# A change to a kernel

A Trainium2 kernel in raw Bass. Each change is traced through the code before it is run; then its result is given, and at the end why.

## The inputs

From the reference program:

~~~python
D_MODEL = 2048
BATCH = 1
SEQ = 256
DEPTH = 1
MLA_HEADS = 8
MLA_Q_RANK = 768
MLA_KV_RANK = 512
MLA_NOPE = 128
MLA_ROPE = 64
MLA_V = 128
ROPE_THETA = 10000.0
Q_BLOCK = 128
NSA_HEADS = 8
NSA_GROUPS = 2
NSA_HPG = NSA_HEADS // NSA_GROUPS
NSA_DK = 192
NSA_DV = 128
CMP_LEN = 32
CMP_STRIDE = 16
CMP_HIDDEN = 256
SLC_LEN = 64
SLC_TOPN = 16
WINDOW = 512
N_BRANCH = 3
NSA_Q_BLOCK = 64
REL_BUCKETS = 32
REL_MAX_DIST = 128
D_FF = 5632
EPS = 1e-6
MIX_WIDTH = MLA_HEADS * MLA_V + NSA_HEADS * NSA_DV
IN_SPLITS = (
    MLA_Q_RANK,
    MLA_KV_RANK,
    MLA_ROPE,
    NSA_HEADS * NSA_DK,
    N_BRANCH * NSA_GROUPS * NSA_DK,
    N_BRANCH * NSA_GROUPS * NSA_DV,
    NSA_HEADS * N_BRANCH,
)
D_IN = sum(IN_SPLITS)
kernel_name = 'hybrid_mla_nsa_macaron_adaln'
_drawn_inputs = setup_inputs
def setup_inputs(seed: int = 0) -> dict:
    key = jax.random.key(seed)
    keys = iter(jax.random.split(key, 40))
    L, D = DEPTH, D_MODEL
    def nrm(shape, s=1.0):
        return jax.random.normal(next(keys), shape, jnp.float32) * s
    def w(shape, fan_in, s=1.0):
        return nrm(shape, s * fan_in ** -0.5)
    def gain(shape):
        return 1.0 + nrm(shape, 0.02)
    return {
        'x': nrm((BATCH, SEQ, D)),
        'c': nrm((BATCH, D)),
        'w_ada': w((L, D, 9 * D), D, 0.5),
        'b_ada': nrm((L, 9 * D), 0.02),
        'norm_ffn1': gain((L, D)),
        'w1_gate': w((L, D, D_FF), D),
        'w1_up': w((L, D, D_FF), D),
        'w1_down': w((L, D_FF, D), D_FF),
        'norm_mix': gain((L, D)),
        'w_in': w((L, D, D_IN), D),
        'mla_q_norm': gain((L, MLA_Q_RANK)),
        'w_uq': w((L, MLA_Q_RANK, MLA_HEADS * (MLA_NOPE + MLA_ROPE)), MLA_Q_RANK),
        'mla_kv_norm': gain((L, MLA_KV_RANK)),
        'w_ukv': w((L, MLA_KV_RANK, MLA_HEADS * (MLA_NOPE + MLA_V)), MLA_KV_RANK),
        'pe_cmp_k': nrm((L, CMP_LEN, NSA_DK), 0.1),
        'w_cmp_k1': w((L, CMP_LEN * NSA_DK, CMP_HIDDEN), CMP_LEN * NSA_DK),
        'w_cmp_k2': w((L, CMP_HIDDEN, NSA_DK), CMP_HIDDEN),
        'pe_cmp_v': nrm((L, CMP_LEN, NSA_DV), 0.1),
        'w_cmp_v1': w((L, CMP_LEN * NSA_DV, CMP_HIDDEN), CMP_LEN * NSA_DV),
        'w_cmp_v2': w((L, CMP_HIDDEN, NSA_DV), CMP_HIDDEN),
        'rel_bias': nrm((REL_BUCKETS, NSA_HEADS), 0.1),
        'w_out': w((L, MIX_WIDTH, D), MIX_WIDTH),
        'norm_ffn2': gain((L, D)),
        'w2_gate': w((L, D, D_FF), D),
        'w2_up': w((L, D, D_FF), D),
        'w2_down': w((L, D_FF, D), D_FF),
        'norm_final': gain((D,)),
    }
def setup_inputs(seed=0):
    import zlib
    import numpy as np
    out = dict(_drawn_inputs(seed))
    spreads = {}
    factors = {'b_ada': 3.779,
     'norm_ffn1': 8.0,
     'norm_mix': 8.0,
     'mla_q_norm': 8.0,
     'mla_kv_norm': 8.0,
     'pe_cmp_k': 8.0,
     'w_cmp_k1': 3.644,
     'w_cmp_k2': 3.633,
     'pe_cmp_v': 40.092,
     'rel_bias': 24.502,
     'norm_ffn2': 23.001,
     'norm_final': 8.504}
    for name, (base, spread) in spreads.items():
        noise = np.random.default_rng([zlib.crc32(name.encode()), seed]).standard_normal(out[name].shape)
        drawn = base * np.exp(spread * noise) if base else spread * noise
        out[name] = __import__('jax').numpy.asarray(drawn.astype(out[name].dtype))
    for name, factor in factors.items():
        out[name] = (out[name] * factor).astype(out[name].dtype)
    return out
~~~

## The kernel

This version passes the check below. Parts that the changes do not touch are left out, as marked.

~~~python
from contextlib import ExitStack
import numpy as np
import concourse.bass as bass
from concourse import mybir
P = 128
F32 = mybir.dt.float32
F32R = mybir.dt.float32r
ALU = mybir.AluOpType
ACT = mybir.ActivationFunctionType
AX = mybir.AxisListType
D, SEQ, FF = 2048, 256, 5632
TT = SEQ // P
KD = D // P
KF = FF // P
CW = 512
Q_RANK, KV_RANK, ROPE, NOPE, VD = 768, 512, 64, 128, 128
HEADS = 8
DK = NOPE + ROPE
GROUPS, HPG = 2, 4
CMP_LEN, CMP_STRIDE, CMP_HID = 32, 16, 256
N_CMP = (SEQ - CMP_LEN) // CMP_STRIDE + 1
BUCKETS, MAX_DIST = 32, 128
# ... lines 23 to 26 left out
C_Q, C_KV, C_KR = 0, Q_RANK, Q_RANK + KV_RANK
# ... lines 28 to 33 left out
RING = 4
ADA_CHUNKS = 9 * D // CW
START_CHUNKS = 8
START_STEPS = 9
HALF = KD // 2
HALVES = 2 * START_CHUNKS
CMP_PANELS = 24
# ... lines 41 to 46 stand in the diff
    panels = STAGES[stage][1]
    whole = panels // RING * RING
    if panels == whole:
        return j % RING
    return j % RING if j < whole - RING else (j - whole + RING) % (RING - 1)
# ... lines 52 to 64 stand in the diff
def count_chunks():
    of = {("start", u): [(u, u % 2)] for u in range(START_CHUNKS)}
    where = ([("gu0", u, [0]) for u in range(1, STAGES["gu0"][0])] + [("dn0", u, [0, 1]) for u in range(4)]
             + [("win", u, [0]) for u in (1, 3, 5, 7)] + [("late", 0, [1]), ("late", 1, [0])]
             + [("gu1", u, [0]) for u in range(1, 5)])
    q = START_CHUNKS
    for stage, u, accs in where:
        of[stage, u] = [(q + e, a) for e, a in enumerate(accs)]
        q += len(accs)
    assert q == ADA_CHUNKS
    before, steps, uses, last, step = {}, {}, [0, 0], [None, None], 0
    for (stage, _), chunks in of.items():
# ... lines 77 to 90 left out
class Unit:
    def __init__(self, stage, first, i=None, step=1, times=1):
        self.stage, self.first, self.i, self.step, self.times = stage, first, i, step, times
    def at(self, f):
        v = [f(self.first + r * self.step) for r in range(self.times)]
        if self.i is None or self.times == 1:
            return v[0]
        by = v[1] - v[0]
        assert all(b - a == by for a, b in zip(v, v[1:])), (self.stage, v)
        return self.i * by + v[0]
    def done(self, j):
        return self.at(lambda u: PANELS[self.stage, u, j][0] + 1)
    def slot(self, j):
        return PANELS[self.stage, self.first, j][3]
    def landed(self, j):
        return self.at(lambda u: 16 * PANELS[self.stage, u, j][1])
    def slot_free(self, j):
        if PANELS[self.stage, self.first, j][2] is None:
            return None
        return self.at(lambda u: PANELS[self.stage, u, j][2] + 1)
def units(eng, stage, first, last, step=1):
    times = (last - first) // step
    assert times * step == last - first
    with eng.Fori(0, times) as i:
        for e in range(step):
            yield Unit(stage, first + e, i, step, times)
# ... lines 117 to 122 left out
def bucket_table():
# ... lines 124 to 130 left out
    table = np.zeros((BUCKETS + 1, 384), np.float32)
    table[bucket, np.arange(384)] = 1.0
# ... lines 133 to 140 left out
def decoder_layer(nc, x, c, w_ada, b_ada, norm_ffn1, w1_gate, w1_up, w1_down, norm_mix, w_in,
# ... lines 142 to 157 left out
    with ExitStack() as ctx:
        def sb(name, shape, dt=F32, within=ctx):
            return within.enter_context(nc.sbuf_tensor(name, shape, dt))
        def sem(name):
            return ctx.enter_context(nc.semaphore(name))
        ident = sb("ident", [P, P])
# ... lines 164 to 177 left out
        with ExitStack() as s:
            acc = sb("ada_acc", [P, 2, CW], within=s)
            b_row = sb("b_row", [P, 2, CW], within=s)
# ... lines 181 to 183 left out
        with ExitStack() as s:
            act_sg = sb("silu_gate", [P, TT, CW], within=s)
# ... lines 186 to 188 left out
        with ExitStack() as s:
            hT_hi = sb("hT_hi", [P, KD, SEQ], F32R, within=s)
            hT_lo = sb("hT_lo", [P, KD, SEQ], F32R, within=s)
# ... lines 192 to 195 left out
            cqT = [sb(f"cqT_{n}", [P, 6, SEQ], F32R, within=s) for n in ("hi", "lo")]
            with ExitStack() as s2:
                ckvT = [sb(f"ckvT_{n}", [P, 4, SEQ], F32R, within=s2) for n in ("hi", "lo")]
# ... lines 199 to 211 left out
        with ExitStack() as s:
# ... lines 213 to 217 left out
            silu_pad = sb("silu_pad", [P, KD, 32], within=s)
# ... lines 219 to 252 left out
        NSA = 2 * HEADS
        ps = ctx.enter_context(nc.psum_tensor("ps", [P, 8, CW], F32))
        T_BANK, ADA_BANK, MISC_BANK = 4, 6, 7
# ... lines 256 to 259 left out
        acc_step = sem("acc_step")
        acc_turned, mod_done = sem("acc_turned"), sem("mod_done")
# ... lines 262 to 267 left out
        gu = [{n: sem(f"{n}{f}") for n in ("silu_done", "prod_done", "prod_turned", "actT_hi_done",
                                          "actT_lo_done")} for f in range(2)]
        to_rstd, to_T = ("squares", "mean", "root", "xn_done", "tmp_done"), ("turned", "T_hi_done", "T_lo_done")
        nrm = {n: {m: sem(f"{m}_{n}") for m in to_rstd + to_T} for n in ("ffn1", "mix", "ffn2", "mla")}
# ... lines 272 to 274 left out
        res = {n: {m: sem(f"{m}_{n}") for m in ("bank_read", "x_added")} for n in ("dn0", "wout", "dn1")}
# ... lines 276 to 282 left out
                                 "gates_done", "cmp_scored", "cmp_ready", "cmp_exped",
                                 "cmp_turned", "cmp_copied", "cmp_pv", "cmp_o", "cmp_w_landed",
                                 "rope_landed", "pads_set", "cmp_pads_set", "pick_set")}
        final_done, final_b_landed, stored = sem("final_done"), sem("final_b_landed"), sem("stored")
# ... lines 287 to 293 stand in the diff
        RSTD_USE = {"ffn1": 1, "mix": 2, "ffn2": 3}
        rstd_mm, rstd_b_done, shifted = sem("rstd_mm"), sem("rstd_b_done"), sem("shifted")
        def shift_col(n, k):
            c = SHIFT_OF[n] * KD + k
# ... lines 298 to 300 left out
        def ada_use(q, p):
            return 2 * (q - START_CHUNKS) + p // RING + 1 + (CMP_PANELS // RING if q >= LATE else 0)
        tile_done = sem("tile_done")
        TILE_BASE, n_units = {}, 0
        for stage in ("dn0", "win", "wout", "dn1"):
            TILE_BASE[stage] = n_units
            n_units += STAGES[stage][0]
        def wait_products(eng, U, t):
            if t == 0 and U.stage in TILE_BASE:
# ... lines 310 to 315 stand in the diff
        @block.sync
        def _(sp):
            def load(U, j, src, width=CW):
                free = U.slot_free(j)
                if free is not None:
                    sp.wait_ge(lo_done, free)
                dst = raw[:, U.slot(j), :].rearrange("p (k n) -> p k n", k=2)[:, :, 0:width]
                sp.dma_start(dst, src).then_inc(raw_landed[U.slot(j)], 16)
            def columns(w, k, U, width=CW):
                return w[:, k:k + 2, bass.ds(U.at(lambda u: u * CW), width)]
            def load_ada(U, e, p):
                col = U.at(lambda u: ada_column(ADA_OF[U.stage, u][e][0]))
                q0, a = ADA_OF[U.stage, U.first][e]
                if p == 0:
                    if ADA_BEFORE[q0][1] is not None:
                        sp.wait_ge(acc_step, U.at(lambda u: ADA_BEFORE[ADA_OF[U.stage, u][e][0]][2]))
                    else:
                        sp.wait_ge(rows_set, 1)
                    sp.dma_start(b_row[0:1, a, :], b_ada[0:1, bass.ds(col * CW, CW)]).then_inc(b_landed[a], 16)
                if q0 == LATE and p < RING:
                    sp.wait_ge(A["cw_used"], CMP_PANELS - RING + p + 1)
                elif U.stage == "gu0":
                    sp.wait_ge(acc_step, ada_steps(U, e, max(0, 2 * (p - RING + 1))))
                else:
                    sp.wait_ge(acc_step, ada_steps(U, e, 2 * (p - RING + 1)))
                sp.dma_start(ada_raw[:, p % RING, :].rearrange("p (k n) -> p k n", k=2),
                             w_ada_t[:, 2 * p:2 * p + 2, bass.ds(col * CW, CW)]).then_inc(ada_landed[p % RING], 16)
# ... lines 343 to 349 left out
            def gate_up(f):
                def panel(U, j):
                    load(U, j, columns((gate_w, up_w)[j % 2][f], j // 2 * 2, U))
                return panel
            def rows_of(w, width=CW):
                return lambda U, j: load(U, j, columns(w, 2 * j, U, width), width)
            def load_half(i):
                q, a = i // 2, i // 2 % 2
                col = ada_column(q) * CW
                if i % 2 == 0:
                    if ADA_BEFORE[q][1] is not None:
                        sp.wait_ge(acc_step, ADA_BEFORE[q][2])
                    else:
                        sp.wait_ge(rows_set, 1)
                    sp.dma_start(b_row[0:1, a, :], b_ada[0:1, col:col + CW]).then_inc(b_landed[a], 16)
                if i >= RING:
                    sp.wait_ge(half_used, i - RING + 1)
                k = i % 2 * HALF
                sp.dma_start(ada_half[:, i % RING, :].rearrange("p (k n) -> p k n", k=HALF),
                             w_ada_t[:, k:k + HALF, col:col + CW]).then_inc(half_landed[i % RING], 16)
# ... lines 370 to 378 stand in the diff
                load_unit(U, rows_of(down_w[0]))
            load_unit(Unit("win", 0), rows_of(w_in_t))
            for U in units(sp, "win", 1, STAGES["win"][0] - 1, 2):
                load_unit(U, rows_of(w_in_t))
            load_unit(Unit("win", STAGES["win"][0] - 1), rows_of(w_in_t, LAST_W))
            sp.wait_ge(copied["win"], 1)
            sp.dma_start(w2k[:, :, :], tiles(w_cmp_k2[0])).then_inc(A["cmp_w_landed"], 16)
            sp.dma_start(w2v[:, :, :], tiles(w_cmp_v2[0])).then_inc(A["cmp_w_landed"], 16)
# ... lines 387 to 392 left out
            for m in range(CMP_PANELS):
                l0 = m % 8 * 4
                if m < RING:
                    sp.wait_ge(acc_step, ADA_STEPS[LATE])
                else:
                    sp.wait_ge(A["cw_used"], m - RING + 1)
# ... lines 399 to 401 left out
                if m == RING:
                    sp.wait_ge(mm_done, Unit("win", STAGES["win"][0] - 1).done(KD // 2 - 1))
                    sp.dma_start(rope_sb[:, :, :, :], rope_c).then_inc(A["rope_landed"], 16)
                    sp.wait_ge(rev_stored, 16)
# ... lines 406 to 427 left out
            sp.wait_ge(gat[2]["gate_b_done"], 4)
# ... lines 429 to 432 left out
            for i, (t, c) in enumerate(FINAL_PIECES):
                sp.wait_ge(final_done, i + 1)
                sl = slice(c * CW, (c + 1) * CW)
                sp.dma_start(out_t[:, t, sl], x_sb[:, t, sl]).then_inc(stored, 16)
            sp.wait_ge(stored, 16 * TT * (D // CW))
        @block.gpsimd
        def _(pool):
            pool.memset(b_row[:, :, :], 0.0).then_inc(rows_set, 1)
            pool.memset(silu_pad[:, :, :], 0.0).then_inc(silu_pad_set, 1)
# ... lines 442 to 447 left out
            def rotate(t1, t2, cos, sin, tmp):
# ... lines 449 to 454 left out
                pool.tensor_tensor(t2, tmp[2], tmp[3], ALU.add).then_inc(pool_step, 1)
# ... lines 456 to 471 left out
            pool.wait_ge(mm_done, Unit("win", STAGES["win"][0] - 1).done(KD // 2 - 1))
# ... lines 473 to 478 left out
            pool.wait_ge(mod_done, LATE)
# ... lines 480 to 491 left out
        def _(pe):
# ... lines 493 to 496 left out
            def panel(U, j, T, k, bank, first, last, width=CW, tile_ready=None):
                signal_tile = last and U.stage in TILE_BASE
                pe.wait_ge(lo_done, U.done(j))
                s = U.slot(j)
                for t in range(TT):
                    if tile_ready is not None:
                        tile_ready(t)
                    for kk in range(2):
                        mm = three(ps[:, bank + t, 0:width], T[0][:, k + kk, t * P:(t + 1) * P],
                                   T[1][:, k + kk, t * P:(t + 1) * P],
                                   w_hi[:, s, kk * CW:kk * CW + width], w_lo[:, s, kk * CW:kk * CW + width],
                                   first and kk == 0, last and kk == 1)
                    if t == 0 and signal_tile:
                        mm.then_inc(tile_done, 1)
                mm.then_inc(mm_done, 1)
            def turn_ada(U, e):
                q = U.at(lambda u: ADA_OF[U.stage, u][e][0])
                a = ADA_OF[U.stage, U.first][e][1]
                pe.wait_ge(acc_step, ada_steps(U, e, START_STEPS if U.stage == "start" else KD))
# ... lines 516 to 533 stand in the diff
                nb = NBANKS[n]
                if r >= nb:
                    pe.wait_ge(nrm[n]["T_lo_done" if n == "o" else "tmp_done"], r - nb + 1)
                if n == "o" and r < HEADS // 2:
# ... lines 538 to 540 left out
                for kk in range(2):
                    for t in range(TT):
                        dst = ps[:, T_BANK + r % nb, (kk * TT + t) * P:(kk * TT + t + 1) * P]
                        mm = pe.transpose(dst, src(2 * r + kk, t), ident[:, :])
                mm.then_inc(nrm[n]["turned"], 1)
            def x_tile(k, t):
                return x_sb[:, t, k * P:(k + 1) * P]
            def spread_rstd(n, bank):
                pe.wait_ge(nrm[n]["xn_done"], 1)
                for t in range(TT):
                    mm = pe.matmul(ps[:, bank, t * P:(t + 1) * P], ones[:, :], diag_r[:, t, :], start=True, stop=True)
                mm.then_inc(rstd_mm, 1)
# ... lines 553 to 556 left out
            def turn_products(f, U):
                pe.wait_ge(gu[f]["prod_done"], U.at(lambda u: 2 * u + 2))
                for b in range(2):
                    for kk in range(2):
                        for t in range(TT):
                            mm = pe.transpose(ps[:, T_BANK + b, (kk * TT + t) * P:(kk * TT + t + 1) * P],
                                              act_sg[:, t, (2 * b + kk) * P:(2 * b + kk + 1) * P], ident[:, :])
                    mm.then_inc(gu[f]["prod_turned"], 1)
            def gate_up_unit(f, U, fresh):
                prev = None if U.first == 0 else before(U)
                for j in range(KD):
                    if fresh:
                        r = j // 2
                        if j % 2 == 0:
                            rounds_ahead(NORM_OF[U.stage], r)
                            pe.wait_ge(nrm[NORM_OF[U.stage]]["T_lo_done"], r + 1)
                    elif j == 0:
                        pe.wait_ge(gu[f]["silu_done"], U.at(lambda u: 2 * u))
                    elif j == 1:
                        pe.wait_ge(gu[f]["prod_done"], U.at(lambda u: 2 * u))
                    panel(U, j, (hT_hi, hT_lo), j // 2 * 2, 2 * (j % 2), j < 2, j >= KD - 2)
                    if j == 13 and (U.stage, U.first) in ADA_OF:
                        turn_ada(U, 0)
                    if not fresh and j == 1:
                        turn_products(f, prev)
            def gate_broadcast(f, c):
# ... lines 583 to 585 left out
                pe.matmul(ps[:, MISC_BANK, :], ones[:, :], norm_tmp[:, c % 2, :], start=True, stop=True).then_inc(gat[f]["gate_mm"], 1)
            def down_unit(f, U):
                stage, L = U.stage, STAGES[U.stage][1]
                done = res[stage]["bank_read"]
                for j in range(L):
                    if j == L - 2 and U.first == 0:
                        pe.wait_ge(gu[f]["actT_lo_done"], 2 * (FF // CW))
                    def tile_ready(t):
                        if j == 0 and U.first > 0:
                            pe.wait_ge(done, U.at(lambda u: 2 * (u - 1) + t + 1))
                        elif j == 0:
                            pe.wait_ge(gu[f]["silu_done"], 2 * (FF // CW))
                    panel(U, j, (act_hi, act_lo), 2 * j, 0, j == 0, j == L - 1, tile_ready=tile_ready)
                    if j == 20 and f == 0:
                        turn_ada(U, 1)
                    if j == 1 and U.first == 0:
                        turn_products(f, Unit(f"gu{f}", FF // CW - 1))
                    if j == 14 and f == 0:
                        turn_ada(U, 0)
                    if U.first == 0 and j in (8, 10, 12, 14):
                        gate_broadcast(2 * f, (j - 8) // 2)
            pe.wait_ge(const_landed, 16 * 10)
            pe.transpose(ps[:, MISC_BANK, 0:NV], v_rows[:, :], ident[0:NV, 0:NV]).then_inc(v_turned, 1)
            def turn_start(q):
                turn_ada(Unit("start", q), 0)
            def first_panel(j):
# ... lines 612 to 617 stand in the diff
            for h in range(HEADS + 1):
                if h >= 4:
                    pe.wait_ge(rev_done, h - 3)
                pe.matmul(ps[:, h % 4, 0:384], rel_rep[:, h, :], bucket_sb[:, :], start=True, stop=True)\
                    .then_inc(rev_mm, 1)
            start_half(2)
            turn_start(0)
            pe.wait_ge(ones_set, 1)
            pe.wait_ge(rev_done, HEADS + 1)
            spread_rstd("ffn1", T_BANK)
            pe.wait_ge(rstd_b_done, 1)
            turn_norm("ffn1", 0, x_tile)
            start_half(3)
            for i in range(START_CHUNKS // 2):
                more = 4 * i + 4 < HALVES
                turn_start(2 * i + 1)
                turn_norm("ffn1", 2 * i + 1, x_tile)
                first_panel(4 * i)
                if more:
                    start_half(4 * i + 4)
                first_panel(4 * i + 1)
                if more:
                    start_half(4 * i + 5)
                first_panel(4 * i + 2)
# ... lines 642 to 651 stand in the diff
                        pe.wait_ge(added, 2 * (r // 2) + 2)
# ... lines 653 to 659 stand in the diff
                down_unit(0, U)
            def project_in(U, width=CW):
                L = STAGES["win"][1]
                for j in range(L):
                    def tile_ready(t):
                        if j == 0 and U.first > 0:
# ... lines 666 to 668 left out
                    if U.first == 0:
# ... lines 670 to 674 left out
            pe.wait_ge(mod_done, ADA_OF["win", 1][0][0])
# ... lines 676 to 679 left out
            def turn_keys(r):
                for i in range(2):
                    for t in range(TT):
# ... lines 683 to 685 left out
                        mm = pe.transpose(ps[0:ROPE, KEY_BANK[r] + 1, cols], proj[:, t, k0 + P:k0 + DK], ident[:, :])
                mm.then_inc(A["k_turned"], 1)
# ... lines 688 to 690 left out
            pe.transpose(ps[:, MISC_BANK, 64:96], pe_sb[:, DK:DK + VD], id32).then_inc(A["pe_turned"], 1)
            pe.wait_ge(copied["win"], 2 * ((C_NV - 1) // CW + 1))
            pe.wait_ge(nrm["mix"]["tmp_done"], KD // 2)
# ... lines 694 to 700 left out
            for g in range(GROUPS):
                for t in range(TT):
                    mm = pe.transpose(ps[:, 2, g * SEQ + t * P:g * SEQ + (t + 1) * P],
                                      proj[:, t, C_NV + g * VD:C_NV + (g + 1) * VD], ident[:, :])
            mm.then_inc(A["v_turned_c"], 1)
            pe.wait_ge(mod_done, LATE)
            pe.wait_ge(A["cmp_pads_set"], 3)
            for m in range(CMP_PANELS):
# ... lines 709 to 711 left out
                pe.wait_ge(ada_landed[m % RING], 16 * (2 * (LATE - START_CHUNKS) + m // RING + 1))
                blocks, rows = ((kpe128, P), (kpe64, ROPE), (vpe, P))[which]
                for l in range(4):
                    mm = pe.matmul(ps[32 * l:32 * l + 32, 6 + which // 2, 0:CMP_HID], blocks[:, l0 + l, :],
                                   ada_raw[0:rows, m % RING, l * CMP_HID:(l + 1) * CMP_HID],
                                   start=m in (0, 16), stop=m in (15, 23))
                mm.then_inc(A["cw_used"], 1)
# ... lines 719 to 727 left out
            def turn_hidden():
# ... lines 729 to 731 left out
                for i in range(4):
                    mm = pe.matmul(ps[:, 4, i * 32:(i + 1) * 32], hid[:, i // 2, i % 2 * P:(i % 2 + 1) * P],
                                   pick[:, :], start=True, stop=True)
                mm.then_inc(A["hid_turned"], 1)
            def compressed_keys():
                pe.wait_ge(A["hidT_copied"], 1)
                pe.wait_ge(A["cmp_w_landed"], 32)
                for rows, c0 in ((P, 0), (ROPE, P)):
                    for i in range(2):
                        mm = pe.matmul(ps[0:rows, 5, c0 // 4:c0 // 4 + n], w2k[:, i, c0:c0 + rows], hidT[:, i, :],
                                       start=i == 0, stop=i == 1)
                mm.then_inc(A["kc_mm"], 1)
            def compressed_values():
                for g in range(GROUPS):
                    for h in range(HPG):
                        for i in range(2):
                            mm = pe.matmul(ps[32 * h:32 * h + N_CMP, 6 + g, h * VD:(h + 1) * VD],
# ... lines 749 to 774 left out
            for t in range(TT):
                mm = pe.transpose(ps[:, T_BANK, t * P:(t + 1) * P], proj[:, t, C_KR - ROPE:C_KR + ROPE], ident[:, :])
# ... lines 777 to 780 left out
            def turn_q(u):
# ... lines 782 to 795 left out
                for t in range(TT):
                    cols = slice(t * P, (t + 1) * P)
                    cols2 = slice(SEQ + t * P, SEQ + (t + 1) * P)
                    if nsa:
                        q0 = C_NQ + h * DK
                        pe.transpose(ps[:, T_BANK, cols], proj[:, t, q0:q0 + NOPE], ident[:, :])
                        mm = pe.transpose(ps[:, T_BANK, cols2], proj[:, t, q0 + NOPE:q0 + NOPE + P], ident[:, :])
                    else:
                        pe.transpose(ps[:, T_BANK, cols], q_mla[:, t, h * DK:h * DK + NOPE], ident[:, :])
                        pe.transpose(ps[:, T_BANK, cols2], kv_mla[:, t, h * 2 * P:h * 2 * P + P], ident[:, :])
                        mm = pe.transpose(ps[:, T_BANK + 1, cols], q_mla[:, t, (h + 1) * DK - P:(h + 1) * DK], ident[:, :])
                mm.then_inc(A["q_turned"], 1)
            def score(u):
# ... lines 809 to 820 left out
                for t in range(TT):
# ... lines 822 to 826 left out
                    mm = pe.matmul(dst, q_rope, kT64[:, kx, 0:w] if nsa else krT[:, 0:w], start=False, stop=True)
                mm.then_inc(A["scored"], 1)
                if nsa and u % 2 == 0:
                    g = h // HPG
                    for t in range(TT):
# ... lines 832 to 834 left out
                        mm = pe.matmul(dst, qkT[:, b, SEQ + t * P:SEQ + (t + 1) * P],
                                       kc64[:, g * N_CMP:(g + 1) * N_CMP], start=False, stop=True)
                    mm.then_inc(A["cmp_scored"], 1)
            def turn_p(u):
# ... lines 839 to 843 left out
                for b in range(3):
                    mm = pe.transpose(ps[:, 6 + u % 2, b * P:(b + 1) * P], probs[:, u % 2, b * P:(b + 1) * P],
                                      ident[:, :])
                mm.then_inc(A["p_turned"], 1)
            def times_v(u):
# ... lines 849 to 851 left out
                for t in range(TT):
                    for kt in range(t + 1):
# ... lines 854 to 858 left out
                        mm = pe.matmul(ps[:, u % 2, t * P:(t + 1) * P], probsT[:, u % 2, (t + kt) * P:(t + kt + 1) * P],
                                       v, start=kt == 0, stop=kt == t)
                mm.then_inc(A["pv_done"], 1)
            def turn_cmp():
                pe.wait_ge(A["qk_copied"], 2 * HEADS)
                pe.wait_ge(A["qr_copied"], HEADS)
                for t in range(TT):
                    pe.wait_ge(A["cmp_exped"], t + 1)
                    for g in range(GROUPS):
                        mm = pe.transpose(ps[:, T_BANK + t, g * P:(g + 1) * P], cmp_p[:, t, g * P:(g + 1) * P],
# ... lines 869 to 879 left out
            last = NSA + HEADS
# ... lines 881 to 895 left out
            def project_out(U):
                L = STAGES["wout"][1]
                for j in range(L):
                    def tile_ready(t):
                        if j == 0 and U.first > 0:
                            pe.wait_ge(res["wout"]["bank_read"], U.at(lambda u: 2 * (u - 1) + t + 1))
                        elif j == 0:
                            pe.wait_ge(A["o_done"], 2 * last)
# ... lines 904 to 913 left out
            pe.wait_ge(A["pT_copied"], last)
# ... lines 915 to 921 left out
            for a, b in ((1, 5), (5, FF // CW)):
                for U in units(pe, "gu1", a, b):
                    gate_up_unit(1, U, False)
            down_unit(1, Unit("dn1", 0))
            for U in units(pe, "dn1", 1, D // CW):
                down_unit(1, U)
        @block.scalar
        def _(act):
            def hi(U, j):
                s = U.slot(j)
                act.wait_ge(raw_landed[s], U.landed(j))
                free = U.slot_free(j)
                if free is not None:
                    act.wait_ge(mm_done, free)
# ... lines 936 to 943 stand in the diff
                    at = U.at(lambda u: (4 * u + 2 * b) * SEQ)
                    act.activation(act_hi[:, :, :].rearrange("p k n -> p (k n)")[:, bass.ds(at, CW)],
                                   ps[:, T_BANK + b, :], ACT.Copy).then_inc(gu[f]["actT_hi_done"], 1)
# ... lines 947 to 959 left out
            def round_hi(n, r, T, k):
# ... lines 961 to 966 left out
                if n == "ffn1":
                    act.wait_ge(mod_done, r // 2 * 2 + 2)
# ... lines 969 to 980 left out
            def copy_rstd(n, bank):
                act.wait_ge(rstd_mm, RSTD_USE[n])
                act.activation(rstd_b[:, :], ps[:, bank, 0:SEQ], ACT.Copy).then_inc(rstd_b_done, 1)
# ... lines 984 to 994 left out
            dma(ident[:, :], ident_c).then_inc(const_landed, 16)
# ... lines 996 to 1007 left out
            act.activation(silu_c[:, :], v_cols[:, VROWS["c"]:NV], ACT.Silu).then_inc(silu_c_done, 1)
            act.wait_ge(silu_pad_set, 1)
            act.activation(silu_pad[:, :, 0], v_cols[:, VROWS["c"]:NV], ACT.Silu).then_inc(silu_c_done, 1)
# ... lines 1011 to 1023 left out
            def gate_up_unit(f, U):
                for j in range(KD):
                    hi(U, j)
                    if j == 1:
                        silu(f, before(U))
                    if j == 3:
                        actT(f, before(U))
# ... lines 1031 to 1051 left out
            copy_rstd("ffn1", T_BANK)
            for j in range(0, KD, 4):
                hi(Unit("gu0", 0), j)
                round_hi("ffn1", j // 2, hT_hi, j)
                hi(Unit("gu0", 0), j + 1)
# ... lines 1057 to 1064 stand in the diff
                gate_up_unit(0, U)
            down_unit(0, Unit("dn0", 0))
            for U in units(act, "dn0", 1, D // CW):
                down_unit(0, U)
            def project_in(U):
                for j in range(STAGES["win"][1]):
                    hi(U, j)
# ... lines 1072 to 1074 left out
            for U in units(act, "win", 1, STAGES["win"][0] - 1, 2):
# ... lines 1076 to 1106 left out
            for i, (stage, u) in enumerate(small_units):
                if i > 0:
                    for j in range(STAGES[stage][1]):
                        hi(Unit(stage, u), j)
                    if i == 1:
                        act.wait_ge(A["hid_turned"], 1)
                        act.activation(hidT[:, :, :], ps[:, 4, 0:P].rearrange("p (i n) -> p i n", n=32)
                                       [:, :, 0:GROUPS * N_CMP], ACT.Silu).then_inc(A["hidT_copied"], 1)
# ... lines 1115 to 1117 left out
            act.activation(krT[ROPE:P, :], ps[ROPE:P, T_BANK, 0:SEQ], ACT.Copy).then_inc(A["kr_copied"], 1)
            def copy_q(u):
# ... lines 1120 to 1126 left out
                act.activation(qkT[:, e % 2, :], ps[:, T_BANK, :], ACT.Copy).then_inc(A["qk_copied"], 1)
# ... lines 1128 to 1138 left out
            last = NSA + HEADS
            for s in range(last + 3):
# ... lines 1141 to 1149 left out
                if s == last:
                    for t in range(TT):
                        act.wait_ge(A["cmp_turned"], t + 1)
                        act.activation(cmp_pT[:, t, :], ps[:, T_BANK + t, 0:SEQ], ACT.Copy).then_inc(A["cmp_copied"], 1)
# ... lines 1154 to 1179 left out
        def _(dve):
# ... lines 1181 to 1186 left out
            def lo(U, j):
                s = U.slot(j)
                dve.wait_ge(hi_done, U.done(j))
                dve.tensor_tensor(part(U, w_lo, s), part(U, raw, s), part(U, w_hi, s).bitcast(F32), ALU.subtract)\
                   .then_inc(lo_done, 1)
            def add_ada(U, e, p):
                q = U.at(lambda u: ADA_OF[U.stage, u][e][0])
                q0, a = ADA_OF[U.stage, U.first][e]
                slot = p % RING
                dve.wait_ge(ada_landed[slot], U.at(lambda u: 16 * ada_use(ADA_OF[U.stage, u][e][0], p)))
                for kk in range(2):
                    k = 2 * p + kk
                    if k == 0:
                        dve.wait_ge(b_landed[a], U.at(lambda u: 16 * (ADA_BEFORE[ADA_OF[U.stage, u][e][0]][0] + 1)))
                        if ADA_BEFORE[q0][1] is not None:
                            dve.wait_ge(acc_turned, U.at(lambda u: ADA_BEFORE[ADA_OF[U.stage, u][e][0]][1] + 1))
                    else:
                        dve.wait_ge(acc_step, ada_steps(U, e, k))
                    dve.scalar_tensor_tensor(acc[:, a, :], ada_raw[:, slot, kk * CW:(kk + 1) * CW], silu_c[:, k:k + 1],
                                             b_row[:, a, :] if k == 0 else acc[:, a, :], ALU.mult, ALU.add)\
                       .then_inc(acc_step, 1)
            def add_start(q):
                a = q % 2
                dve.wait_ge(half_used, 2 * q + 2)
# ... lines 1211 to 1224 stand in the diff
                for i, (a, b, size) in enumerate(parts):
                    ins = dve.tensor_scalar(stat[:, 1, a:b], stat[:, 0, a:b], 1.0 / size, EPS, ALU.mult, ALU.add)
                ins.then_inc(nrm[n]["mean"], 1)
                dve.wait_ge(nrm[n]["root"], 1)
# ... lines 1229 to 1232 left out
                then_wait(dve.tensor_scalar(e, e, -0.5, 1.5, ALU.mult, ALU.add))
                then_wait(dve.tensor_tensor(out_, r, e, ALU.mult))
            def x_rstd(n):
                dve.wait_ge(nrm[n]["squares"], 2 * (D // CW))
                then_wait(dve.tensor_reduce(stat[:, 0, 0:TT], x_sq[:, :, :], AX.X, ALU.add))
# ... lines 1238 to 1243 left out
            def make_scale(n, seg, mods):
                dve.wait_ge(mod_done, mods)
                g0 = VROWS[n]
                then_wait(dve.scalar_tensor_tensor(scale_cols[:, :], mod_cols[:, seg * KD:(seg + 1) * KD], 1.0,
# ... lines 1248 to 1276 left out
            def product(f, U):
                dve.wait_ge(mm_done, U.done(KD - 1))
                for t in range(TT):
                    dve.wait_ge(gu[f]["silu_done"], U.at(lambda u: 2 * u + t + 1))
                    dve.tensor_tensor(act_sg[:, t, :], act_sg[:, t, :], ps[:, 2 + t, :], ALU.mult)\
                       .then_inc(gu[f]["prod_done"], 1)
            def actT_low(f, U):
                flat = [a[:, :, :].rearrange("p k n -> p (k n)") for a in (act_hi, act_lo)]
                for b in range(2):
                    dve.wait_ge(gu[f]["actT_hi_done"], U.at(lambda u: 2 * u + b + 1))
                    at = U.at(lambda u: (4 * u + 2 * b) * SEQ)
                    dve.tensor_tensor(flat[1][:, bass.ds(at, CW)], ps[:, T_BANK + b, :],
                                      flat[0][:, bass.ds(at, CW)].bitcast(F32), ALU.subtract)\
                       .then_inc(gu[f]["actT_lo_done"], 1)
            def residual(U, gate):
                s = res[U.stage]
                at = U.at(lambda u: u * CW)
                for t in range(TT):
# ... lines 1295 to 1299 left out
                    dve.tensor_tensor(xs, xs, act_sg[:, t, :], ALU.add).then_inc(s["x_added"], 1)
# ... lines 1301 to 1313 left out
            dve.tensor_copy(v_cols[:, :], ps[:, MISC_BANK, 0:NV]).then_inc(v_done, 1)
            dve.wait_ge(silu_c_done, 1)
            def sum_start(q):
                sum_ada(Unit("start", q), 0)
            def first_features(i):
                cols = slice(4 * i, 4 * i + 4)
                g0 = VROWS["ffn1"]
                dve.wait_ge(mod_done, 2 * i + 1)
                then_wait(dve.scalar_tensor_tensor(scale_cols[:, cols], mod_cols[:, KD + 4 * i:KD + 4 * i + 4], 1.0,
                                                   v_cols[:, g0 + 4 * i:g0 + 4 * i + 4], ALU.add, ALU.mult))
                round_tmp("ffn1", 2 * i)
# ... lines 1325 to 1330 stand in the diff
            first_features(0)
            add_start(1)
            for i in range(START_CHUNKS // 2):
                sum_start(2 * i + 1)
                first_lo(4 * i)
                round_tmp("ffn1", 2 * i + 1)
                first_lo(4 * i + 1, 4 * i + 2, 4 * i + 3)
                if i + 1 < START_CHUNKS // 2:
# ... lines 1339 to 1345 stand in the diff
                norm_x(n)
                lo(U, 0)
                for r in range(2):
                    round_tmp(n, r)
                round_lo(n, 0)
                lo(U, 1)
                round_lo(n, 1)
                for j in range(2, STAGES[U.stage][1]):
                    if j % per == 0 and j // per >= 2:
                        round_tmp(n, j // per)
                    lo(U, j)
# ... lines 1357 to 1360 left out
            def ada_between(U, j):
                if (U.stage, U.first) not in ADA_OF:
                    return
                p = j - ada_after[U.stage]
                if 0 <= p < 8 * len(ADA_OF[U.stage, U.first]):
                    add_ada(U, p // 8, p % 8)
                if U.stage in ("gu0", "gu1") and j == KD - 1:
                    sum_ada(U, 0)
                if U.stage == "dn0" and j in (17, 21):
                    sum_ada(U, int(j == 21))
            def gate_up_unit(f, U):
# ... lines 1372 to 1377 stand in the diff
                    ada_between(U, j)
            def down_unit(f, U):
                L = STAGES[U.stage][1]
                for j in range(L):
                    lo(U, j)
                    if j == 1:
                        if U.first == 0:
                            product(f, Unit(f"gu{f}", FF // CW - 1))
                        else:
                            residual(before(U), gate_b)
                    if j == 3:
                        if U.first == 0:
                            actT_low(f, Unit(f"gu{f}", FF // CW - 1))
# ... lines 1391 to 1397 stand in the diff
                gate_up_unit(0, U)
            down_unit(0, Unit("dn0", 0))
            for U in units(dve, "dn0", 1, D // CW):
# ... lines 1401 to 1403 left out
            for U in units(dve, "win", 1, STAGES["win"][0] - 1, 2):
                for j in range(8):
                    lo(U, j)
                    ada_between(U, j)
                    if j == 3 and U.first % 2 == 0:
# ... lines 1409 to 1450 left out
            then_wait(dve.tensor_scalar(gates[:, :, :], gates[:, :, :], 1.0, None, ALU.add))
# ... lines 1452 to 1514 left out
            def cmp_logits():
                then_wait(dve.memset(cmp_p[:, :, 0:SEQ], 0.0))
                dve.wait_ge(A["cmp_scored"], HEADS)
                for t in range(TT):
                    first = (1 - t) * P + CMP_LEN - 1
# ... lines 1520 to 1545 left out
            last = NSA + HEADS
# ... lines 1547 to 1623 left out
~~~

## The check

Each version is built for the chip and then run in the instruction-level simulator with its race detector on. The run must end, and the outputs must be finite and agree with the reference within bounds. A version can fail by a data race, a semaphore race, a deadlock, NaN or inf, wrong values, a read of memory that it has not written, or a refusal by the build. The simulator fills memory that was never written with NaN and refuses most reads of bytes that still belong to an earlier tile. The race detector takes semaphore waits and drains, with what follows from them, as order. Queue order serves between TensorE's matmuls and transposes, except in the row-tile case below; on another engine it does not order a compute instruction's write after an earlier compute instruction's read, whatever the distance. It also counts as data races, when nothing orders them, two engines on one PSUM bank and 32-partition quadrant, reads included; two matmuls from different row tiles of one tiling mode into one bank and quadrant; and two Pool instructions in which different Q7 cores both read or both write the same 16 partitions, the cores being counted from each operand's start partition. A wait on an engine's compute instruction covers its earlier compute instructions. Most reads of SBUF or PSUM bytes last written under another tensor's name are refused, padding included.

## Change 1, to the kernel above

~~~diff
--- before.py
+++ after.py
@@ -41,6 +41,9 @@
 STAGES = {"gu0": (FF // CW, KD), "dn0": (D // CW, KF // 2), "win": (D_IN // CW + 1, KD // 2),
           "uq": (HEADS * DK // CW, Q_RANK // P // 2), "ukv": (HEADS * 2 * P // CW, KV_RANK // P // 2),
           "wout": (D // CW, KD // 2), "gu1": (FF // CW, KD), "dn1": (D // CW, KF // 2)}
+QUARTERS = [[(0, 4 * i), (0, 4 * i + 1), (0, 4 * i + 2), (0, 4 * i + 3), (1, 4 * i), (1, 4 * i + 2)] for i in range(4)]
+UP_AFTER = [(1, j) for j in range(1, KD, 2)]
+FIRST_PANELS = [p for quarter in QUARTERS for p in quarter] + UP_AFTER
 def slot_of(stage, j, last):
     if stage in ("uq", "ukv"):
         return min(range(RING), key=lambda s: last[s])
@@ -52,13 +55,15 @@
 def count_panels():
     table, uses, last, n = {}, [0] * RING, [None] * RING, 0
     for stage, (units, panels) in STAGES.items():
-        for u in range(units):
-            for j in range(panels):
-                s = slot_of(stage, j, last)
-                uses[s] += 1
-                table[stage, u, j] = (n, uses[s], last[s], s)
-                last[s] = n
-                n += 1
+        order = [(u, j) for u in range(units) for j in range(panels)]
+        if stage == "gu0":
+            order = FIRST_PANELS + order[2 * panels:]
+        for u, j in order:
+            s = n % RING if stage == "gu0" else slot_of(stage, j, last)
+            uses[s] += 1
+            table[stage, u, j] = (n, uses[s], last[s], s)
+            last[s] = n
+            n += 1
     return table
 def ada_column(q):
     return (1 - q % 2) * (START_CHUNKS // 2) + q // 2 if q < START_CHUNKS else q
@@ -287,7 +292,8 @@
         NORM_OF = {"gu0": "ffn1", "win": "mix", "gu1": "ffn2", "wout": "o"}
         ada_after = {"gu0": 4, "dn0": 4, "win": 0, "gu1": 4}
         NBANKS = {"ffn1": 1, "mix": 3, "ffn2": 2, "mla": 2, "o": 3}
-        ROW_BANK = (MISC_BANK, T_BANK + 1)
+        ROW_BANK = T_BANK + 1
+        GATE1_BANK = 6
         FINAL_PIECES = [(t, c) for t in range(TT) for c in range(D // CW)]
         KEY_BANK = (T_BANK, 2, T_BANK)
         SHIFT_OF = {"ffn1": 0, "mix": 3, "ffn2": 6}
@@ -310,6 +316,8 @@
                 eng.wait_ge(tile_done, U.at(lambda u: TILE_BASE[U.stage] + u + 1))
             else:
                 eng.wait_ge(mm_done, U.done(STAGES[U.stage][1] - 1))
+        def ada_bank(U):
+            return ROW_BANK if U.stage == "start" or (U.stage, U.first) == ("gu0", 1) else ADA_BANK
         def ada_steps(U, e, n):
             return U.at(lambda u: ADA_STEPS[ADA_OF[U.stage, u][e][0]] + n)
         block = ctx.enter_context(nc.Block())
@@ -370,9 +378,15 @@
             for q in range(START_CHUNKS // 2):
                 for i in range(4 * q, 4 * q + 4):
                     load_half(i)
-                for j in range(4 * q, 4 * q + 4):
-                    gate_up(0)(Unit("gu0", 0), j)
-            for U in units(sp, "gu0", 1, STAGES["gu0"][0]):
+                for u, j in QUARTERS[q]:
+                    gate_up(0)(Unit("gu0", u), j)
+            for p in range(RING):
+                load_ada(Unit("gu0", 1), 0, p)
+            for i, (u, j) in enumerate(UP_AFTER):
+                gate_up(0)(Unit("gu0", u), j)
+                if RING + i < 8:
+                    load_ada(Unit("gu0", 1), 0, RING + i)
+            for U in units(sp, "gu0", 2, STAGES["gu0"][0]):
                 load_unit(U, gate_up(0))
             load_unit(Unit("dn0", 0), rows_of(down_w[0]))
             for U in units(sp, "dn0", 1, STAGES["dn0"][0]):
@@ -516,18 +530,18 @@
                 if not (U.stage == "start" and U.first == 0):
                     pe.wait_ge(mod_done, q)
                 for b in range(4):
-                    mm = pe.transpose(ps[:, ADA_BANK, b * P:(b + 1) * P], acc[:, a, b * P:(b + 1) * P], ident[:, :])
+                    mm = pe.transpose(ps[:, ada_bank(U), b * P:(b + 1) * P], acc[:, a, b * P:(b + 1) * P], ident[:, :])
                 mm.then_inc(acc_turned, 1)
             def start_half(i):
                 q = i // 2
                 if i == 0:
                     pe.wait_ge(silu_c_done, 2)
-                if i % 2 == 0 and q >= 2:
-                    pe.wait_ge(acc_step, START_STEPS * (q - 1))
+                if i % 2 == 0 and q >= 1:
+                    pe.wait_ge(mod_done, q)
                 pe.wait_ge(half_landed[i % RING], 16 * (i // RING + 1))
                 for kk in range(HALF):
                     k, g = i % 2 * HALF + kk, kk % 4
-                    mm = pe.matmul(ps[32 * g:32 * g + 32, ROW_BANK[q % 2], :], silu_pad[:, k, :],
+                    mm = pe.matmul(ps[32 * g:32 * g + 32, ROW_BANK, :], silu_pad[:, k, :],
                                    ada_half[:, i % RING, kk * CW:(kk + 1) * CW], start=k < 4, stop=k >= KD - 4)
                 mm.then_inc(half_used, 1)
             def turn_norm(n, r, src):
@@ -612,6 +626,8 @@
                 if j % 2 == 0:
                     pe.wait_ge(nrm["ffn1"]["T_lo_done"], j // 2 + 1)
                 panel(Unit("gu0", 0), j, (hT_hi, hT_lo), j // 2 * 2, 2 * (j % 2), j < 2, j >= KD - 2)
+            def second_panel(j):
+                panel(Unit("gu0", 1), j, (hT_hi, hT_lo), j // 2 * 2, 2 if j % 2 else GATE1_BANK, j < 2, j >= KD - 2)
             start_half(0)
             start_half(1)
             pe.wait_ge(rel_rep_set, 1)
@@ -642,10 +658,19 @@
                 if more:
                     turn_start(2 * i + 2)
                     turn_norm("ffn1", 2 * i + 2, x_tile)
-                    start_half(4 * i + 6)
                 first_panel(4 * i + 3)
                 if more:
+                    start_half(4 * i + 6)
+                second_panel(4 * i)
+                second_panel(4 * i + 2)
+                if more:
                     start_half(4 * i + 7)
+            pe.wait_ge(gu[0]["prod_done"], 2)
+            for _, j in UP_AFTER:
+                second_panel(j)
+                if j == 1:
+                    turn_products(0, Unit("gu0", 0))
+            turn_ada(Unit("gu0", 1), 0)
             def first_rounds(n, src, added=None):
                 for r in range(NBANKS[n]):
                     if added is not None:
@@ -653,7 +678,7 @@
                     turn_norm(n, r, src)
                     if r == 0 and n in RSTD_USE:
                         spread_rstd(n, MISC_BANK)
-            for U in units(pe, "gu0", 1, FF // CW):
+            for U in units(pe, "gu0", 2, FF // CW):
                 gate_up_unit(0, U, False)
             down_unit(0, Unit("dn0", 0))
             for U in units(pe, "dn0", 1, D // CW):
@@ -936,8 +961,9 @@
                 act.activation(part(U, w_hi, s), part(U, raw, s), ACT.Copy).then_inc(hi_done, 1)
             def silu(f, U):
                 act.wait_ge(mm_done, U.done(KD - 2))
-                for t in range(TT):
-                    act.activation(act_sg[:, t, :], ps[:, t, :], ACT.Silu).then_inc(gu[f]["silu_done"], 1)
+                bank = GATE1_BANK if (U.stage, U.first) == ("gu0", 1) else 0
+                for t in range(TT):
+                    act.activation(act_sg[:, t, :], ps[:, bank + t, :], ACT.Silu).then_inc(gu[f]["silu_done"], 1)
             def actT(f, U):
                 for b in range(2):
                     act.wait_ge(gu[f]["prod_turned"], U.at(lambda u: 2 * u + b + 1))
@@ -1057,8 +1083,15 @@
                 round_hi("ffn1", j // 2 + 1, hT_hi, j + 2)
                 hi(Unit("gu0", 0), j + 2)
                 hi(Unit("gu0", 0), j + 3)
-            for U in units(act, "gu0", 1, 4):
-                gate_up_unit(0, U)
+                hi(Unit("gu0", 1), j)
+                hi(Unit("gu0", 1), j + 2)
+            silu(0, Unit("gu0", 0))
+            for _, j in UP_AFTER:
+                hi(Unit("gu0", 1), j)
+                if j == 3:
+                    actT(0, Unit("gu0", 0))
+            gate_up_unit(0, Unit("gu0", 2))
+            gate_up_unit(0, Unit("gu0", 3))
             act.wait_ge(rev_done, HEADS + 1)
             dma(bias_scratch.ap(), rev_b[:, :, :]).then_inc(rev_stored, 16)
             for U in units(act, "gu0", 4, FF // CW):
@@ -1211,14 +1244,14 @@
                 dve.wait_ge(b_landed[a], 16 * (ADA_BEFORE[q][0] + 1))
                 if ADA_BEFORE[q][1] is not None:
                     dve.wait_ge(acc_turned, ADA_BEFORE[q][1] + 1)
-                dve.tensor_tensor(acc[:, a, :], ps[:, ROW_BANK[a], :], b_row[:, a, :], ALU.add)\
+                dve.tensor_tensor(acc[:, a, :], ps[:, ROW_BANK, :], b_row[:, a, :], ALU.add)\
                    .then_inc(acc_step, START_STEPS)
             def sum_ada(U, e):
                 q = U.at(lambda u: ADA_OF[U.stage, u][e][0])
                 dve.wait_ge(acc_turned, q + 1)
                 col = U.at(lambda u: ada_column(ADA_OF[U.stage, u][e][0]))
                 dve.tensor_reduce(mod_cols[:, bass.ds(col * 4, 4)],
-                                  ps[:, ADA_BANK, :].rearrange("p (b n) -> p b n", b=4), AX.X, ALU.add)\
+                                  ps[:, ada_bank(U), :].rearrange("p (b n) -> p b n", b=4), AX.X, ALU.add)\
                    .then_inc(mod_done, 1)
             def rstd(n, parts):
                 w = parts[-1][1]
@@ -1325,6 +1358,9 @@
             def first_lo(*panels):
                 for j in panels:
                     lo(Unit("gu0", 0), j)
+            def second_lo(*panels):
+                for j in panels:
+                    lo(Unit("gu0", 1), j)
             add_start(0)
             sum_start(0)
             norm_x("ffn1")
@@ -1339,7 +1375,17 @@
                     add_start(2 * i + 2)
                     sum_start(2 * i + 2)
                     first_features(i + 1)
+                second_lo(4 * i, 4 * i + 2)
+                if i + 1 < START_CHUNKS // 2:
                     add_start(2 * i + 3)
+            add_ada(Unit("gu0", 1), 0, 0)
+            product(0, Unit("gu0", 0))
+            for i, (_, j) in enumerate(UP_AFTER):
+                second_lo(j)
+                if i == 1:
+                    actT_low(0, Unit("gu0", 0))
+                if i < 7:
+                    add_ada(Unit("gu0", 1), 0, i + 1)
             def fresh_unit(U, n, scale, mods, per, prev):
                 make_scale(n, scale, mods)
                 prev()
@@ -1372,6 +1418,8 @@
                 for j in range(KD):
                     lo(U, j)
                     if j == 1:
+                        if (U.stage, U.first) == ("gu0", 2):
+                            sum_ada(Unit("gu0", 1), 0)
                         product(f, before(U))
                     if j == 3:
                         actT_low(f, before(U))
@@ -1391,7 +1439,8 @@
                     if U.first == 0 and j in (6, 8, 10, 12):
                         gate_diag(2 * f, (j - 6) // 2, 2 + 6 * f)
                     ada_between(U, j)
-            for U in units(dve, "gu0", 1, 6):
+            gate_up_unit(0, Unit("gu0", 2))
+            for U in units(dve, "gu0", 3, 6):
                 gate_up_unit(0, U)
             dve.wait_ge(rev_stored, 16)
             for U in units(dve, "gu0", 6, FF // CW):
~~~

### Trace

1. The diff, hunk by hunk.
 - QUARTERS, UP_AFTER, FIRST_PANELS: a new panel order for gu0 units 0 and 1.
 - `count_panels`: uses that order, with slot `n % RING`.
 - Constants: `ROW_BANK = T_BANK + 1` is 5, `GATE1_BANK` is 6.
 - `ada_bank`: bank 5 for start chunks and gu0 unit 1, otherwise bank 6.
 - SP: loads in the new order, with `load_ada` for gu0 unit 1 between them.
 - PE `turn_ada`: target bank is `ada_bank(U)`.
 - PE `start_half`: the wait becomes `mod_done >= q` for `q >= 1`, and the output bank is always 5.
 - PE: new `second_panel`; the start loop moves `start_half(4 * i + 6)` and adds unit 1's panels. Unit 1's up panels and `turn_ada` follow, and the unit loop starts at 2.
 - ACT: `silu` picks bank 6 for unit 1; `hi` calls in the new order.
 - DVE: `add_start` and `sum_ada` use the new banks; `second_lo`, interleaved `add_ada`, `product` and `actT_low`; unit 2 sums unit 1's chunk.

2. Panel table. The quarters hold 6 × 4 = 24 panels and UP_AFTER holds 8, so 32 = 2 × KD. Unit 0 has every j from 0 to 15. Unit 1 gets j = 0, 2, ..., 14 from the quarters and the odd ones after. Unit 2 then starts at n = 32 with `n % RING` equal to `j % 4`, and its previous users are n - 4, so the index expressions of `Unit.at` stay affine from unit 2 on. No assert of the table fires.

3. Do the four queues follow one order? Quarter 0: SP loads (0,0),(0,1),(0,2),(0,3),(1,0),(1,2). ACT does `hi` of j, j+1, j+2, j+3, then unit 1's j and j+2. DVE does `first_lo(4 * i)`, `first_lo(4 * i + 1, 4 * i + 2, 4 * i + 3)`, `second_lo(4 * i, 4 * i + 2)`. PE does four `first_panel` and two `second_panel`. All agree, so the panel counters mean what `done` says.

4. Now the start chunks, whose rows and transposes share bank 5. `start_half` with real numbers:
 - i = 0: q = 0, no wait beyond `silu_c_done` and the landing.
 - i = 1: odd, no new wait.
 - i = 2: q = 1, `i % 2 == 0 and q >= 1` holds, so `pe.wait_ge(mod_done, 1)`. The old condition `q >= 2` gave no wait here.
 - i = 3: odd, no wait.
 - i = 4: q = 2, waits `mod_done >= 2`.

5. Who raises `mod_done` to 1? The printed increment is in `sum_ada`: `.then_inc(mod_done, 1)`. On DVE the order is `add_start(0)`, `sum_start(0)`. `sum_start(0)` first executes `dve.wait_ge(acc_turned, q + 1)`, which is `acc_turned >= 1`.

6. Who raises `acc_turned` to 1? `turn_ada` on PE: `mm.then_inc(acc_turned, 1)`, called for chunk 0 by `turn_start(0)`. Where is it on the PE queue? The unchanged lines after the bucket matmuls read `start_half(2)` and then `turn_start(0)`. The hunks around them end at old line 617 and resume at 642, and these two calls sit at 623 and 624, so neither is moved.

7. Can the cycle be broken? PE stands at `start_half(2)` waiting for `mod_done >= 1`. DVE stands at `sum_start(0)` waiting for `acc_turned >= 1`. Only the PE instruction behind the blocked wait supplies that. Could an omitted line raise `mod_done` earlier? Its counts are tied to chunks: `turn_ada` for chunk q waits `mod_done >= q` to mean sums 0 to q - 1 are finished, and `first_features(i)` waits `2 * i + 1` after `sum_start(2 * i)`. An extra early increment would break those meanings, and `acc_turned` is used as `q + 1` in the same way. The cycle is closed on every schedule.

8. Does PE reach the point? `start_half(0)` and `start_half(1)` need ada halves and `silu_pad`. The bucket matmuls for h = 4 to 8 wait `rev_done >= h - 3`; its producer is omitted, but those lines are unchanged from the passing version. An earlier conflict would need bank 5. Only halves 0 and 1 write it, and `add_start(0)` reads it after `half_used >= 2`, while PE's bucket matmuls use banks 0 to 3. Nothing races before the stop.

9. Later trips of the start loop, had it run. For i = 0, `start_half(4)` needs `mod_done >= 2`; `turn_start(1)` stands before it. `start_half(6)` needs 3, and `turn_start(2)` stands before it. The middle trip i = 1 has `start_half(8)` needing 4 after `turn_start(3)`. The last trip skips them. Only the prologue call has the order reversed.

10. Unit 1 banks. Gate panels go to 6 and 7, up panels to 2 and 3. PE waits `prod_done >= 2` before overwriting 2 and 3, and DVE issues `product(0, Unit("gu0", 0))` before `second_lo` of the odd panels. That holds. `silu` reads 6 and 7 for unit 1, and PE's unit 2 waits `silu_done >= 4` at j = 0, ahead of its own chunk transpose into bank 6.

11. Bank 5 after the loop: `turn_products` fills 4 and 5, ACT reads them after `hi(1,3)`, and DVE's `actT_low` comes before `second_lo(5)`. `turn_ada` follows `second_panel(15)`, which waits for that panel's `lo_done`, so the readers are finished. DVE then runs `sum_ada` of unit 1 in unit 2 before `product`, and PE's `turn_products` there waits `prod_done >= 4`. This ordering is sound.

12. `add_ada` for chunk 8: p = 0 before `product`, p = 1 to 7 in the loop, giving the 16 steps that `turn_ada` wants. Whether `ada_raw` overlays `ada_half` is in omitted lines; `load_ada` waits for all 72 start steps in any case.

13. Weighing. The one fault found is certain and comes in the prologue: PE's new wait for `mod_done >= 1` is ahead of the transpose that lets DVE produce it. Forecast: the run stops with PE and DVE waiting on each other, before any gate or up panel is multiplied.

Verdict before the run: it deadlocks (chance of passing: 2 in 100).

### Result

The version deadlocked.

~~~text
DeadlockException: Deadlock detected!
simulate(): machine quiescent with 31 timeline(s) still parked — deadlock:
  core 0 I-1788: parked on SemWait { wait: SyncWait { sync_type: semaphore, id: 147, ant_name: Some("T_hi_done_ffn1"), wait_mode: sem_ge_imm, wait_value: Some(1), wait_reg: None }, receive_overhead_ns: 35 }
  core 0 I-1916: parked on SemWait { wait: SyncWait { sync_type: semaphore, id: 115, ant_name: Some("mod_done"), wait_mode: sem_ge_imm, wait_value: Some(1), wait_reg: None }, receive_overhead_ns: 12 }
  core 0 I-65: parked on SemWait { wait: SyncWait { sync_type: semaphore, id: 105, ant_name: Some("lo_done"), wait_mode: sem_ge_imm, wait_value: Some(1), wait_reg: None }, receive_overhead_ns: 0 }
[cut]
~~~

## Trying a fix

Steps 4 to 7 found this fault: I-1916's `mod_done` >= 1 is PE's wait in `start_half(2)`. The waits on `T_hi_done_ffn1` and `lo_done` follow from it; the rest is cut. A repair that keeps bank 5 shared must issue `turn_start(0)` first and keep the shared-bank guard.

~~~diff
--- before.py
+++ after.py
@@ -637,6 +637,6 @@
                 pe.matmul(ps[:, h % 4, 0:384], rel_rep[:, h, :], bucket_sb[:, :], start=True, stop=True)\
                     .then_inc(rev_mm, 1)
+            turn_start(0)
             start_half(2)
-            turn_start(0)
             pe.wait_ge(ones_set, 1)
             pe.wait_ge(rev_done, HEADS + 1)
~~~

After the swap, `turn_start(0)` needs only `add_start(0)`, fed by halves 0 and 1; `sum_start(0)` then raises `mod_done` to 1 before `start_half(2)` overwrites bank 5. Half 3 still precedes `turn_start(1)`, and the later halves follow their transposes. No count or space changes. The risk is a second fault in the rest of the new schedule, such as an overlay or a helper in left-out lines; the printed banks and counts agree, so a pass is likely. Chance of passing: 80 in 100.

The patched version passed the check.

The run confirms that the swap ends the deadlock and that the rest of the new schedule passes in the simulator; the patched version was not run on a chip. The message names no engine for I-1916, and `first_features(0)` on DVE also waits for `mod_done` >= 1, so placing I-1916 in `start_half(2)` is read from the code; either way `mod_done` stayed below 1, and the passing swap bears out the cycle. The patch cures the fault: bank 5 stays shared and the `mod_done` guard stays. It gives up no part of the change, only issuing `start_half(2)` ahead of `turn_start(0)`, which one bank rules out. The loop's even halves already follow their transposes, so no other place needs mending.

## Why change 1 failed

The rule comes from the code: a wait cannot be met by an increment queued behind it on the same engine, nor by one on another engine that depends on such an increment.

The same call order stands in the kernel before change 1. There `q >= 2` gave `start_half(2)` no such wait, and the second row bank made that safe.

A chip would be harmed too: the Trainium skill's page "Debugging Trainium Hangs" lists unsatisfiable semaphore waits as a cause of hangs.

The trace in hindsight. Steps 4 to 7 decided it, and they hold. Step 8 rested on left-out lines for the producer of `rev_done`. Step 12 rested on them for the value of `ADA_STEPS` behind its 72 steps, and left the overlay of `ada_raw` and `ada_half` open. Step 7 inferred from the meaning of the counts that no hidden line raises `mod_done` early; the parked wait at value 1 agrees with that. The patched version keeps the bank plan and panel order of steps 2, 3 and 9 to 12, so its pass settles their open doubts for the simulator.

To carry over. When two buffers are merged into one and a wait is added to guard the reuse, follow that wait's producer chain back across engines and check, in the prologue as well as the loop, that no link stands behind the wait on its own queue.
